# Spreading the last attention pair's output scales through the tensor engine, with new lags for the other pairs' scale round trip

A Trainium2 kernel in raw Bass, reviewed for correctness before it was run.

## The reference

~~~python
import math
import jax, jax.numpy as jnp
from jax import lax
import numpy as np
D_MODEL = 1024
BATCH = 1
SEQ = 2048
DEPTH = 1
W_A = D_MODEL // 2
CONV_A_WIDTH = 31
DIFF_HEAD_DIM = 64
N_DIFF_HEADS = 4
W_B = N_DIFF_HEADS * 2 * DIFF_HEAD_DIM
W_C = D_MODEL // 2
CONV_C_WIDTH = 3
N_BRANCH = 3
Q_BLOCK = 128
NORM_EPS = 1e-6
SUBLN_EPS = 1e-5
SPLIT_SIZES = (W_A, W_A, W_A,
               W_B, W_B, W_B, W_B,
               W_C, W_C, W_C, W_C,
               N_BRANCH * D_MODEL)
N_IN = sum(SPLIT_SIZES)
SPLIT_IDX = tuple(int(i) for i in np.cumsum(SPLIT_SIZES)[:-1])
kernel_name = "hybrid_conformer_diffattn_shortconv_gated"
def rmsnorm(x, g, eps=NORM_EPS):
    xf = x.astype(jnp.float32)
    y = xf * lax.rsqrt(jnp.mean(xf * xf, axis=-1, keepdims=True) + eps)
    return (y * g.astype(jnp.float32)).astype(x.dtype)
def layernorm(x, g, b, eps=NORM_EPS):
    xf = x.astype(jnp.float32)
    mu = jnp.mean(xf, axis=-1, keepdims=True)
    var = jnp.mean(jnp.square(xf - mu), axis=-1, keepdims=True)
    y = (xf - mu) * lax.rsqrt(var + eps)
    return (y * g.astype(jnp.float32) + b.astype(jnp.float32)).astype(x.dtype)
def causal_depthwise_conv(u, w):
    k, c = w.shape
    return lax.conv_general_dilated(
        u, w[:, None, :].astype(u.dtype), window_strides=(1,), padding=[(k - 1, 0)],
        dimension_numbers=("NWC", "WIO", "NWC"), feature_group_count=c)
def diff_attention(q, k, v, lam):
    b, s, h, _, dh = q.shape
    nb = s // Q_BLOCK
    qf = q.astype(jnp.float32) * (dh ** -0.5)
    kf = k.astype(jnp.float32)
    vf = v.astype(jnp.float32)
    q_blocks = jnp.moveaxis(qf.reshape(b, nb, Q_BLOCK, h, 2, dh), 1, 0)
    starts = jnp.arange(nb, dtype=jnp.int32) * Q_BLOCK
    kpos = jnp.arange(s, dtype=jnp.int32)
    def one_block(args):
        qb, start = args
        scores = jnp.einsum("bqhmd,bkhmd->bhmqk", qb, kf)
        qpos = start + jnp.arange(Q_BLOCK, dtype=jnp.int32)
        causal = kpos[None, :] <= qpos[:, None]
        scores = jnp.where(causal, scores, -jnp.inf)
        p = jax.nn.softmax(scores, axis=-1)
        a = p[:, :, 0] - lam * p[:, :, 1]
        return jnp.einsum("bhqk,bkhe->bqhe", a, vf)
    o = lax.map(one_block, (q_blocks, starts))
    return jnp.moveaxis(o, 0, 1).reshape(b, s, h, 2 * dh)
def setup_inputs(seed: int = 0) -> dict:
    key = jax.random.key(seed)
    ks = jax.random.split(key, 20)
    f32 = jnp.float32
    nrm = lambda k, shape, scale: jax.random.normal(k, shape, f32) * scale
    return {
        "x": jax.random.normal(ks[0], (BATCH, SEQ, D_MODEL), f32),
        "norm_g": 1.0 + nrm(ks[1], (DEPTH, D_MODEL), 0.05),
        "w_in": nrm(ks[2], (DEPTH, D_MODEL, N_IN), D_MODEL ** -0.5),
        "gate_b": nrm(ks[3], (DEPTH, N_BRANCH * D_MODEL), 0.02),
        "conv_a_w": nrm(ks[4], (DEPTH, CONV_A_WIDTH, W_A), CONV_A_WIDTH ** -0.5),
        "conv_a_b": nrm(ks[5], (DEPTH, W_A), 0.02),
        "ln_a_g": 1.0 + nrm(ks[6], (DEPTH, W_A), 0.05),
        "ln_a_b": nrm(ks[7], (DEPTH, W_A), 0.02),
        "w_a_out": nrm(ks[8], (DEPTH, W_A, D_MODEL), W_A ** -0.5),
        "lam_q1": nrm(ks[9], (DEPTH, DIFF_HEAD_DIM), 0.1),
        "lam_k1": nrm(ks[10], (DEPTH, DIFF_HEAD_DIM), 0.1),
        "lam_q2": nrm(ks[11], (DEPTH, DIFF_HEAD_DIM), 0.1),
        "lam_k2": nrm(ks[12], (DEPTH, DIFF_HEAD_DIM), 0.1),
        "subln_g": 1.0 + nrm(ks[13], (DEPTH, 2 * DIFF_HEAD_DIM), 0.05),
        "w_b_out": nrm(ks[14], (DEPTH, W_B, D_MODEL), W_B ** -0.5),
        "conv_c_w": nrm(ks[15], (DEPTH, CONV_C_WIDTH, W_C), CONV_C_WIDTH ** -0.5),
        "w_c_out": nrm(ks[16], (DEPTH, W_C, D_MODEL), W_C ** -0.5),
        "w_o": nrm(ks[17], (DEPTH, D_MODEL, D_MODEL), D_MODEL ** -0.5),
        "final_g": 1.0 + nrm(ks[18], (D_MODEL,), 0.05),
    }
def reference(x, norm_g, w_in, gate_b, conv_a_w, conv_a_b, ln_a_g, ln_a_b, w_a_out,
              lam_q1, lam_k1, lam_q2, lam_k2, subln_g, w_b_out, conv_c_w, w_c_out,
              w_o, final_g):
    b, s, _ = x.shape
    for l in range(DEPTH):
        h = rmsnorm(x, norm_g[l])
        proj = h @ w_in[l].astype(h.dtype)
        (a_val, a_gate, a_z, q, k, v, b_z,
         c_b, c_c, c_x, c_z, gates) = jnp.split(proj, SPLIT_IDX, axis=-1)
        u = a_val * jax.nn.sigmoid(a_gate)
        u = causal_depthwise_conv(u, conv_a_w[l]) + conv_a_b[l].astype(u.dtype)
        u = jax.nn.silu(layernorm(u, ln_a_g[l], ln_a_b[l]))
        y_a = (u * jax.nn.silu(a_z)) @ w_a_out[l].astype(u.dtype)
        lam_init = 0.8 - 0.6 * math.exp(-0.3 * l)
        lam = (jnp.exp(jnp.sum(lam_q1[l].astype(jnp.float32) * lam_k1[l].astype(jnp.float32)))
               - jnp.exp(jnp.sum(lam_q2[l].astype(jnp.float32) * lam_k2[l].astype(jnp.float32)))
               + lam_init)
        qh = q.reshape(b, s, N_DIFF_HEADS, 2, DIFF_HEAD_DIM)
        kh = k.reshape(b, s, N_DIFF_HEADS, 2, DIFF_HEAD_DIM)
        vh = v.reshape(b, s, N_DIFF_HEADS, 2 * DIFF_HEAD_DIM)
        o = diff_attention(qh, kh, vh, lam)
        o = rmsnorm(o, subln_g[l], SUBLN_EPS) * (1.0 - lam_init)
        o = o.reshape(b, s, W_B).astype(x.dtype)
        y_b = (o * jax.nn.silu(b_z)) @ w_b_out[l].astype(o.dtype)
        yc = c_b * causal_depthwise_conv(c_c * c_x, conv_c_w[l])
        y_c = (yc * jax.nn.silu(c_z)) @ w_c_out[l].astype(yc.dtype)
        g = jax.nn.sigmoid(gates + gate_b[l].astype(gates.dtype)).reshape(b, s, N_BRANCH, D_MODEL)
        merged = g[:, :, 0] * y_a + g[:, :, 1] * y_b + g[:, :, 2] * y_c
        x = x + merged @ w_o[l].astype(merged.dtype)
    return rmsnorm(x, final_g)
_drawn_inputs = setup_inputs
def setup_inputs(seed=0):
    import zlib
    import numpy as np
    out = dict(_drawn_inputs(seed))
    spreads = {}
    factors = {'gate_b': 8.0,
     'conv_a_b': 8.0,
     'ln_a_g': 5.205,
     'ln_a_b': 24.757,
     'lam_q1': 30.025,
     'lam_k1': 44.299,
     'lam_k2': 34.584,
     'subln_g': 4.714,
     'lam_q2': 8.0}
    for name, (base, spread) in spreads.items():
        noise = np.random.default_rng([zlib.crc32(name.encode()), seed]).standard_normal(out[name].shape)
        drawn = base * np.exp(spread * noise) if base else spread * noise
        out[name] = __import__('jax').numpy.asarray(drawn.astype(out[name].dtype))
    for name, factor in factors.items():
        out[name] = (out[name] * factor).astype(out[name].dtype)
    return out
~~~

## The kernel before

This version passed the check below.

Parts that the change does not touch are left out, as marked.

~~~python
from contextlib import ExitStack
import concourse.bass as bass
from concourse import mybir
import numpy as np
F32 = mybir.dt.float32
F32R = mybir.dt.float32r
ALU = mybir.AluOpType
ACT = mybir.ActivationFunctionType
AX = mybir.AxisListType
P = 128
D = 1024
SEQ = 2048
CHUNK = 512
NCHUNK = SEQ // CHUNK
NT = CHUNK // P
KT = D // P
H = 4
KB = 4
TAPS_A = 31
TAPS_C = 3
HALO_A = TAPS_A - 1
HALO_C = TAPS_C - 1
HEAD_TILES = 11
Q_, K_, AG, AV, V_, AZ, CC_, BZ, CX, CB, CZ = range(HEAD_TILES)
M_OUT = 8
NORM_EPS = 1e-6
SUBLN_EPS = 1e-5
LAM_INIT = 0.8 - 0.6 * 1.0
MASKED = -(2.0 ** 100)
FLT_MAX = float(np.finfo(np.float32).max)
OMAX = 2.0 ** 64
OSCALE = 2.0 ** -4
QSCALE = 0.125
COL_CW = 0
COL_CB = COL_CW + H * TAPS_A
COL_LG = COL_CB + H
COL_LB = COL_LG + H
COL_CC = COL_LB + H
COL_GB = COL_CC + H * TAPS_C
COL_SG = COL_GB + 3 * M_OUT
COL_NG = COL_SG + 1
COLS = COL_NG + KT
W_SLOTS = 3
W_GA = H * HEAD_TILES
W_MID = W_GA + M_OUT
W_YA = W_MID + 3 * M_OUT
W_FIN = W_YA + M_OUT // 2
WO_T = 8
W_CHUNK = W_FIN + WO_T
PARTS = 6
FIN_SIGNALS = WO_T + 3
SPAN = PARTS * W_CHUNK
END = SPAN * NCHUNK
HEAD_STEPS = PARTS * HEAD_TILES
G_GA = H * HEAD_TILES
G_MID = G_GA + M_OUT
G_YA = G_MID + 4 * M_OUT
G_CHUNK = G_YA + M_OUT
BANK_CHUNK = G_CHUNK // 2
# ... lines 60 to 92 left out
def loads_before(c, h, j):
    return H * (c - 1 - j) + h
def pair_at(c, h, q):
    return 2 * (H * c + h) + q
def turns_in(c):
# ... lines 98 to 108 left out
SCORE_AT = 17
SCORE_SPAN = 55
MAX_LAG = (1, 1, 1, 1)
EXP_LAG = (2, 2, 2, 2)
MAX_ODD = (-15, -5, -3, -1)
EXP_ODD = (-14, -4, -1, -1)
WDIFF_LAG = (3, 3, 3, 3)
WEXP_LAG = (4, 4, 4, 4)
SUM_LAG = (5, 5, 5, 5)
SCALE_LAG = (6, 6, 4, 6)
COMB_LAG = (8, 7, 7, 7)
TURN_LAG = (12, 11, 10, 10)
TURN_GAP = (8, 6, 4, 3)
HI_LAG = (0, 0, 0, -1)
LO_LAG = (1, 1, 1, 0)
PV_LAG = (4, 4, 4, 4)
OCOPY_LAG = (5, 5, 5, 5)
CLAMP_LAG = (6, 6, 6, 6)
OSQ_LAG = (7, 7, 7, 7)
OSUM_LAG = (10, 10, 10, 9)
OVAR_LAG = (11, 11, 11, 10)
OPOW_LAG = (11, 11, 11, 11)
OSCALE_LAG = (13, 13, 13, 12)
SPREAD_LAG = (14, 14, 14, 13)
BACK_LAG = (18, 18, 18, 17)
ZB_LAG = (22, 22, 22, 21)
ZBHI_LAG = (23, 23, 23, 22)
ZBLO_LAG = (24, 24, 24, 23)
Q_LO_AT = 3
K_LO_AT = 1
Z_AT = 1
VTURN_AT = 42
VHI_AT = 43
VLO_AT = 44
ZCHI_AT = 69
ZCLO_AT = 70
LN_AT = (408, 408, 408, 414)
LN_CENTER_AT = 2
LN_SQ_AT = 3
LN_ADD_AT = 5
LN_VAR_AT = 10
LN_POW_AT = 10
LN_SPREAD_AT = 13
LN_APPLY_AT = 15
LN_TANH_AT = 18
LN_PROD_AT = 21
ZA_HI_AT = 23
ZA_LO_AT = 24
XN_AT = 444
XS_AT = 460
XT_LOADS = 4
XT_LOAD_AT = 451
XT_LOAD_STEP = 6
XRES_STEP = 4
XT_AT = 461
XT_STEP = 5
XT_HI = 1
XT_LO = 2
GATE_END = PARTS * (W_GA + 1)
MID_STEPS = 3 * PARTS
MID_AT = PARTS * W_MID
YA_AT = PARTS * W_YA
FIN_AT = PARTS * W_FIN
# ... lines 172 to 180 left out
UNITS = [unit_table(c) for c in range(NCHUNK)]
# ... lines 182 to 193 left out
                    p = score_step(c, h, 2 * q + 1, c) + TURN_LAG[c] + TURN_GAP[c] * (2 * j + g)
                    table.setdefault(p, []).append((h, q, j, g))
    return table
TURNED = [turned_table(c) for c in range(NCHUNK)]
def turned_at(c, p):
    return TURNED[c].get(p, ())
def pairs_at(c, p):
    return [(h, q) for h, q, j, g in turned_at(c, p) if j == c and g == q]
SPARE = 13
def room_table(c):
    free = [(r, None) for r in range(SPARE if c == 0 else 4 * KB)]
    room, last = {}, {}
    for p in range(SPAN):
        for j in range(c + 1):
            for h, t in tiles_at(c, p - COMB_LAG[c] - j):
                r = room[h, t, j, 1][0]
                free.append((r, ("comb", unit(c, h, t, j) + 1)))
                last[r] = p, free[-1][1]
        for h, q, j, g in turned_at(c, p):
            if g == 1 or (j == c and q == 0):
                for i in range(2):
                    r = room[h, 2 * q + i, j, 0][0]
                    free.append((r, ("turn", turned(c, h, q, j, g) + 1)))
                    last[r] = p, free[-1][1]
        for h, t, j in units_of(c, p - EXP_LAG[c], 0) + units_of(c, p - EXP_ODD[c], 1):
            for m in range(2):
                room[h, t, j, m] = free.pop(0)
    gates = sorted((last.get(r, (0, None)) + (r,) for r in range(2 * KB)), key=lambda x: (x[0], x[2]))
    return room, [(r, done) for p, done, r in gates]
HEAD_TAPS = (58, 46, 24, 0)
HEADS_FROM = 40
HEADS_TO = 264
AFTER_FROM = 268
DVE_SPLITS = 44
DVE_SPLIT_AT = 3
OPENING_LAG = 2
OPENING = [(r, k - OPENING_LAG * r) for k in range(KT + OPENING_LAG) for r in range(2)
           if 0 <= k - OPENING_LAG * r < KT]
def tap_table(c):
    table = {}
    total, first = H * TAPS_A, HEAD_TAPS[c]
    for n in range(total):
        h, k = divmod(n, TAPS_A)
        if n < first:
            a, b = HEADS_FROM, HEADS_TO
            p = max(a + n * (b - a) // first, HEAD_STEPS * h + 26)
        else:
            a, b = AFTER_FROM, LN_AT[c] - 1
# ... lines 242 to 244 left out
ROOMS = [room_table(c) for c in range(NCHUNK)]
TAPS = [tap_table(c) for c in range(NCHUNK)]
def turn_table():
    order = {}
    for c in range(NCHUNK):
        for p in range(SPAN):
            for h in range(H):
                if p == HEAD_STEPS * h + VTURN_AT:
                    order["v", c, h] = len(order)
            for h, q, j, g in turned_at(c, p):
                order["u", c, h, q, j, g] = len(order)
            for h, q in pairs_at(c, p - OSUM_LAG[c]):
                order["o", c, h, q] = len(order)
    return order
TURN = turn_table()
LAST_O = [max(TURN["o", c, h, q] for h in range(H) for q in range(2)) for c in range(NCHUNK)]
def build(nc, x, x_t, w_stream, cols, final_g, lam_v, out, kd, vd, ws, rs):
    with ExitStack() as ctx:
        def sb(name, shape, dt=F32):
            return ctx.enter_context(nc.sbuf_tensor(name, shape, dt))
        def psum(name, shape):
            return ctx.enter_context(nc.psum_tensor(name, shape, F32))
        def sem(name):
            return ctx.enter_context(nc.semaphore(name))
        hT = sb("hT", [P, 2, KT, CHUNK], F32R)
        KM = sb("KM", [P, 2, SEQ], F32R)
        VM = sb("VM", [P, SEQ // P, 2 * P], F32R)
        mTh = KM[:, :, :].rearrange("p m (k n) -> p (m k) n", n=CHUNK)
        mTl = VM[:, :, :].rearrange("p (m k) n -> p m (k n)", m=M_OUT)
        PX = sb("PX", [P, 2, KB, 2, CHUNK])
        xres = PX[:, 1, :, :, :].rearrange("p t m n -> p t (m n)")
        ZA = sb("ZA", [P, 2, KB, CHUNK], F32R)
        QM = ZA[:, 0, 0:2, :]
        AT = ZA[:, 1, :, :].rearrange("p (u a) n -> p u a n", u=2)
        ZB = sb("ZB", [P, 2, KB, CHUNK], F32R)
        ZC = sb("ZC", [P, 2, KB, CHUNK], F32R)
        Wraw = sb("Wraw", [P, 2, D])
        Wp = sb("Wp", [P, W_SLOTS, 2, D], F32R)
        SZA = sb("SZA", [P, H, CHUNK])
        UC = sb("UC", [P, H, CHUNK])
        UA = sb("UA", [P, H * (HALO_A + CHUNK)])
        U4 = UA[:, :].rearrange("p (h n) -> p h n", h=H)
        AS = UA[:, 0:H * CHUNK].rearrange("p (h n) -> p h n", h=H)
        ffull = UA[:, D:2 * D]
        V2 = sb("V2", [P, HALO_C + CHUNK])
        VT = V2[:, 0:CHUNK]
        ACCS = sb("ACCS", [P, 2, CHUNK])
        ACC, ACC2 = ACCS[:, 0, :], ACCS[:, 1, :]
        junk = ACCS[:, :, :].rearrange("p a n -> p (a n)")
        CT = sb("CT", [P, CHUNK])
        lamt = CT[:, 0:256].rearrange("p (a n) -> p a n", n=64)
        Y = sb("Y", [P, CHUNK])
        TG = sb("TG", [P, 2, CHUNK])
        SZB = sb("SZB", [P, CHUNK])
        LT = [SZB[:, :], Y[:, :], ACC2, VT]
# ... lines 300 to 315 left out
        lamd = sb("lamd", [P, 4])
        ost = sb("ost", [P, 6, 2])
        xst = sb("xst", [P, 6, NT])
        rst = sb("rst", [P, 6, NT])
        nhalf = sb("nhalf", [P, 4])
        lnst = sb("lnst", [P, 5, NT])
        PJ = [psum(f"PJ{b}", [P, CHUNK]) for b in range(2)]
        SC = [psum(f"SC{b}", [P, 2, CHUNK]) for b in range(2)]
        TB = psum("TB", [P, CHUNK])
        OB = psum("OB", [P, CHUNK])
        FIRST_BANKS = [OB, SC[1][:, 1, :]]
        FIN_BANKS = [[SC[0][:, 0, :], SC[0][:, 1, :], SC[1][:, 0, :], SC[1][:, 1, :]],
# ... lines 328 to 344 left out
        masked = sem("masked")
        qk_done, sc_free = sem("qk_done"), [sem("sc_free0"), sem("sc_free1")]
        negm_ready, wdiff_ready, wexp_done = sem("negm_ready"), sem("wdiff_ready"), sem("wexp_done")
        sc_ready, half_done, comb_done = sem("sc_ready"), sem("half_done"), sem("comb_done")
        t_done, at_hi, tb_free = sem("t_done"), sem("at_hi"), sem("tb_free")
        pv_done, ob_free, o_ready, osq_done = sem("pv_done"), sem("ob_free"), sem("o_ready"), sem("osq_done")
        osum_done, ovar_ready, opow_done, on_ready, o_spread, zf_ready = (
            sem("osum_done"), sem("ovar_ready"), sem("opow_done"), sem("on_ready"), sem("o_spread"), sem("zf_ready"))
        o_copied, gate_copied, scale_stored = sem("o_copied"), sem("gate_copied"), sem("scale_stored")
        zb_hi, zb_lo = sem("zb_hi"), sem("zb_lo")
        zcf_ready, zc_hi, zc_lo = sem("zcf_ready"), sem("zc_hi"), sem("zc_lo")
        conv_done, ln_sum, ln_mean, ln_d, ln_sq, ln_sqsum, var_done = (
            sem("conv_done"), sem("ln_sum"), sem("ln_mean"), sem("ln_d"), sem("ln_sq"), sem("ln_sqsum"), sem("var_done"))
        ln_var, ln_pow, ln_diag, ln_bcast, ln_n, ln_tanh = (
            sem("ln_var"), sem("ln_pow"), sem("ln_diag"), sem("ln_bcast"), sem("ln_n"), sem("ln_tanh"))
        zaf_ready, za_hi, za_lo = sem("zaf_ready"), sem("za_hi"), sem("za_lo")
        s_ready, acc_ready, mt_hi, mt_lo = sem("s_ready"), sem("acc_ready"), sem("mt_hi"), sem("mt_lo")
        xsq_done, xvar_ready, xpow_done, x_diag_ready = (
            sem("xsq_done"), sem("xvar_ready"), sem("xpow_done"), sem("x_diag_ready"))
# ... lines 364 to 373 left out
        def room_free(eng, done):
            if done is not None:
                eng.wait_ge(comb_done if done[0] == "comb" else t_done, done[1])
        def pair_rooms(c):
            if c > 0:
                return [Wraw[:, k // 4, k % 4 * 2 * P:(k % 4 + 1) * 2 * P] for k in range(5)]
# ... lines 380 to 404 left out
        def _(sp):
# ... lines 406 to 460 left out
            def store_values(c, h):
                sp.wait_ge(tb_free, TURN["v", c, h] + 1)
                sp.dma_start(vd[h, :, NT * c:NT * (c + 1), :],
                             VM[:, NT * c:NT * (c + 1), :].bitcast(F32)).then_inc(v_stored, 16)
# ... lines 465 to 471 left out
            load_xt(0, 0)
            sp.dma_start(col[:, :], cols[:, :]).then_inc(col_in, 16)
            load_raw(1)
            for q in range(1, XT_LOADS):
                load_xt(0, q)
            sp.dma_start(lamt[:, :, :].rearrange("p a n -> p (a n)"),
                         lam_v[0:1, :].to_broadcast([P, 256])).then_inc(lam_in, 16)
            for w in range(W_SLOTS):
                store_split(w)
                load_raw(w + 2)
            for c in range(NCHUNK):
                for p in range(SPAN):
# ... lines 484 to 515 left out
                    if p == LN_AT[c] + LN_POW_AT + 1:
                        sp.wait_ge(var_done, c + 1)
                        sp.dma_start(ffull, final_g[0:1, :].to_broadcast([P, D])).then_inc(f_loaded, 16)
                    if c < NCHUNK - 1:
                        if p == XN_AT - 8:
# ... lines 521 to 526 left out
                            if p == XT_LOAD_AT + XT_LOAD_STEP * q:
                                load_xt(c + 1, q)
                    for t in range(NT):
                        if p == FIN_AT + 5 + XRES_STEP * t:
                            load_xres(c, t)
            for t in range(NT):
                store_rows(NCHUNK - 1, t)
            sp.wait_ge(out_stored, 16 * NT * NCHUNK)
            sp.wait_ge(k_stored, 16 * H * (NCHUNK - 1))
            sp.wait_ge(scale_stored, 16 * pair_at(NCHUNK, 0, 0))
            sp.wait_ge(v_stored, 16 * H * (NCHUNK - 1))
        @block.tensor
        def _(pe):
            def weight_ready(c, i):
                if c == 0:
                    pe.wait_ge(w_lo, i + 1)
                else:
                    k, w = weight_slot(c, i), W_CHUNK * c + i
                    pe.wait_ge(w_back[k], 16 * (w // W_SLOTS - (W_CHUNK - 1 - k) // W_SLOTS))
            def project(c, r, i, ktiles, rhs, lo, hi, off=0):
                slot = weight_slot(c, i)
                for n in range(lo, hi):
                    k, q = divmod(n, 3)
                    wt = Wp[:, slot, 1 if q == 2 else 0, off + k * P:off + (k + 1) * P]
                    mm = pe.matmul(pj(c, r)[:, :], wt, rhs[:, 1 if q == 1 else 0, k, :],
                                   start=(n == 0), stop=(n == 3 * ktiles - 1))
                if hi == 3 * ktiles:
                    mm.then_inc(group_done, 1)
            def free_bank(c, r):
                if r == 1:
# ... lines 557 to 585 left out
            def fin_part(c, i, part):
# ... lines 587 to 597 left out
                for n in range(4 * part, 4 * part + 4):
# ... lines 599 to 605 left out
                    if n % PARTS == PARTS - 1 and (i == WO_T - 1 or t == NT - 1):
                        mm.then_inc(fin_done, 1)
            def spread_scales(c):
                if c > 0:
                    pe.wait_ge(tb_free, LAST_O[c - 1] + 1)
                    pe.wait_ge(ln_n, H * c)
                for t in range(NT):
                    pe.wait_ge(x_diag_ready, NT * c + t + 1)
                    mm = pe.matmul(TB[:, t * P:(t + 1) * P], onesf[:, :], xdiag[:, t * P:(t + 1) * P],
                                   start=True, stop=True)
                mm.then_inc(x_spread_done, 1)
            def scores(c, h, t, j):
                pair = [(t, j), divmod(t * (c + 1) + j + 1, c + 1)]
# ... lines 619 to 626 left out
                for t, j in pair:
                    k, w = score_slot(c, h, t, j), width(c, t, j)
                    for n, (ql, kl) in enumerate(((0, 0), (0, 1), (1, 0))):
                        for m in range(2):
                            rows = slice(64 * m, 64 * m + 64)
                            mm = pe.matmul(SC[k][:, m, 0:w], QM[rows, ql, t * P:(t + 1) * P],
                                           KM[rows, kl, j * CHUNK:j * CHUNK + w], start=(n == 0),
                                           stop=(n == 2))
                    mm.then_inc(qk_done, 1)
            def turn_a(c, h, q, j, g):
                pe.wait_ge(comb_done, unit(c, h, 2 * q + 1, j) + 1)
                wait(pe, tb_free, TURN["u", c, h, q, j, g])
                for n, (b, i) in enumerate(turned_blocks(c, q, j, g)):
                    mm = pe.transpose(TB[:, n * P:(n + 1) * P],
                                      probs(c, h, 2 * q + i, j, 0)[:, b * P:(b + 1) * P], identf[:, :])
                mm.then_inc(t_done, 1)
            def times_v(c, h, q, j, g):
                n = pair_at(c, h, q)
                pe.wait_ge(tb_free, TURN["u", c, h, q, j, g] + 1)
                u = turned(c, h, q, j, g)
                first, last = j == 0 and g == 0, j == c and g == q
                if first:
                    wait(pe, ob_free, n)
                    if h == 0 and q == 0:
                        wait(pe, fin_freed, 8 * c)
                    if q == 0:
                        pe.wait_ge(tb_free, TURN["v", c, h] + 1)
                if q == 0 and g == 0 and j < c:
                    pe.wait_ge(v_loaded[j], 16 * (loads_before(c, h, j) + 1))
                whole = j < c or len(turned_blocks(c, q, j, g)) == 4
                blk = 4 * j + 2 * g
                hi, lo = VM[:, blk, 0:P], VM[:, blk, P:2 * P]
# ... lines 659 to 663 left out
                pe.matmul(O2[:, 0, d1], lo1, AT[:, u % 2, 0, a1], start=False, stop=False)
                pe.matmul(O2[:, 0, :], lo, AT[:, u % 2, 0, a0], start=False, stop=last).then_inc(pv_done, 1)
            def sum_squares(c, h, q):
                squares = pair_rooms(c)[1]
                pe.wait_ge(osq_done, pair_at(c, h, q) + 1)
                wait(pe, tb_free, TURN["o", c, h, q])
                for i in range(2):
                    mm = pe.matmul(TB[:, i:i + 1], squares[:, i * P:(i + 1) * P], onesf[:, 0:1], start=True, stop=True)
                mm.then_inc(osum_done, 1)
            def turn_values(c, h):
                r = head_group(h, V_)
                pe.wait_ge(pj_free[bank(r)], bank_use(c, r) + 1)
                wait(pe, tb_free, TURN["v", c, h])
                for b in range(NT):
                    mm = pe.transpose(TB[:, b * P:(b + 1) * P], VT[:, b * P:(b + 1) * P], identf[:, :])
                mm.then_inc(v_turned, 1)
            def ln_means(c):
                pe.wait_ge(ln_sum, c + 1)
                pe.wait_ge(tb_free, LAST_O[c] + 1)
                pe.matmul(TB[:, :], onesn[:, :], Y[:, :], start=True, stop=True).then_inc(ln_mean, 1)
            def ln_vars(c):
                pe.wait_ge(ln_sqsum, 3 * (c + 1))
                pe.wait_ge(ob_free, 2 * H * (c + 1))
                for t in range(NT):
                    mm = pe.matmul(OB[:, t:t + 1], AS[:, 0, t * P:(t + 1) * P], onesn[:, 0:1], start=True, stop=True)
                mm.then_inc(var_done, 1)
            def ln_spread(c):
                pe.wait_ge(ln_diag, c + 1)
                pe.wait_ge(ln_d, H * (c + 1))
                pe.matmul(TB[:, :], onesf[:, :], ACC, start=True, stop=True).then_inc(ln_bcast, 1)
            pe.wait_ge(const_pool, 7)
            spread_scales(0)
            for c in range(NCHUNK):
                if c > 0:
                    pe.wait_ge(h_lo, KT * (c + 1))
                for p in range(SPAN):
                    for h in range(H):
                        if p == HEAD_STEPS * h + VTURN_AT:
                            turn_values(c, h)
                    for u in units_of(c, p, 0):
                        scores(c, *u)
                    for u in turned_at(c, p):
                        turn_a(c, *u)
                    for u in pairs_at(c, p - OSUM_LAG[c]):
                        sum_squares(c, *u)
                    for u in turned_at(c, p - PV_LAG[c]):
                        times_v(c, *u)
                    if p == LN_AT[c]:
                        ln_means(c)
                    if p == LN_AT[c] + LN_VAR_AT:
                        ln_vars(c)
                    if p == LN_AT[c] + LN_SPREAD_AT:
                        ln_spread(c)
                    if c + 1 < NCHUNK and p == XS_AT:
                        spread_scales(c + 1)
# ... lines 719 to 734 left out
        def _(act):
# ... lines 736 to 819 left out
            def turned_hi(c, h, q, j, g):
                u, w = turned(c, h, q, j, g), P * len(turned_blocks(c, q, j, g))
                act.wait_ge(t_done, u + 1)
                wait(act, pv_done, u - 1)
                if h == 0 and q == 0 and j == 0:
                    wait(act, group_done, G_CHUNK * c)
                act.activation(AT[:, u % 2, 0, 0:w], TB[:, 0:w], ACT.Copy).then_inc(at_hi, 1)
            def o_copy(c, h, q):
                n, r = pair_at(c, h, q), head_group(h, BZ)
                wait(act, zf_ready, n)
                act.wait_ge(pj_free[bank(r)], bank_use(c, r) + 1)
                act.activation(pair_rooms(c)[2], SZB[:, 2 * P * q:2 * P * (q + 1)], ACT.Copy).then_inc(gate_copied, 1)
                act.wait_ge(pv_done, turned(c, h, q, c, q) + 1)
                act.activation(pair_rooms(c)[0], O2[:, 0, :], ACT.Copy).then_inc(o_copied, 1)
            def o_square(c, h, q):
                squares = pair_rooms(c)[1]
                act.wait_ge(o_ready, pair_at(c, h, q) + 1)
                act.activation(squares, squares, ACT.Square, scale=OSCALE).then_inc(osq_done, 1)
            def store_scales(c, h, q):
                n = pair_at(c, h, q)
                act.wait_ge(on_ready, n + 1)
                act.dma_start(rs[n, :, :].rearrange("i p -> p i"), ost[:, 5, :], allow_slow_non_contiguous=True).then_inc(scale_stored, 16)
            def load_scales(c, h, q):
                n = pair_at(c, h, q)
                act.wait_ge(scale_stored, 16 * (n + 1))
                act.dma_start(pair_rooms(c)[4], rs[n:n + 1, :, :].rearrange("o i p -> o (i p)").to_broadcast([P, 2 * P])
                              ).then_inc(o_spread, 16)
            def zb_hi_pair(c, h, q):
                act.wait_ge(zf_ready, pair_at(c, h, q) + 1)
                if q == 0 and h == 0:
                    wait(act, group_done, G_CHUNK * c)
                act.activation(ZB[:, 0, h, 2 * P * q:2 * P * (q + 1)], pair_rooms(c)[3], ACT.Copy).then_inc(zb_hi, 1)
            def zc_hi_part(c, h):
                act.wait_ge(zcf_ready, head_at(c, h) + 1)
                if h == 0:
                    wait(act, group_done, G_CHUNK * c)
                act.activation(ZC[:, 0, h, :], CT[:, :], ACT.Copy).then_inc(zc_hi, 1)
            def gate(c, m, g):
# ... lines 858 to 866 left out
                n = COL_GB + g * M_OUT + m
                act.activation(dst, PJ[bank(r)][:, :], ACT.Tanh, scale=0.5, bias=col[:, n:n + 1]
                               ).then_inc(pj_free[bank(r)], 1)
            def ln_square(c, h):
# ... lines 871 to 902 left out
            for c in range(NCHUNK):
                for p in range(SPAN):
# ... lines 905 to 921 left out
                        if c > 0:
                            weight_exp(c, *u)
                    for j in range(c + 1):
                        for u in tiles_at(c, p - SCALE_LAG[c] - j):
                            scale_unit(c, *u, j)
                    for u in pairs_at(c, p - OCOPY_LAG[c]):
                        o_copy(c, *u)
                    for u in pairs_at(c, p - OSQ_LAG[c]):
                        o_square(c, *u)
                    for u in pairs_at(c, p - SPREAD_LAG[c]):
                        store_scales(c, *u)
                    for u in pairs_at(c, p - BACK_LAG[c]):
                        load_scales(c, *u)
                    for u in pairs_at(c, p - ZBHI_LAG[c]):
                        zb_hi_pair(c, *u)
                    if c == 0 and p % PARTS == 1 and W_SLOTS <= p // PARTS + 2 < W_CHUNK:
                        split_hi(p // PARTS + 2)
                    for m in range(M_OUT):
                        if p == GATE_END + PARTS * m:
                            gate(c, m, 0)
                        if p == MID_AT + MID_STEPS * m + PARTS:
                            gate(c, m, 1)
                        if p == MID_AT + MID_STEPS * m + 2 * PARTS:
# ... lines 945 to 965 left out
        def _(pool):
# ... lines 967 to 977 left out
            def o_power(c, h, q):
                pool.wait_ge(ovar_ready, pair_at(c, h, q) + 1)
                pool.tensor_tensor(ost[:, 4, :], ost[:, 2, :], nhalf[:, 0:2], ALU.pow).then_inc(opow_done, 1)
            def ln_power(c):
                pool.wait_ge(ln_var, c + 1)
                pool.tensor_tensor(lnst[:, 3, :], lnst[:, 1, :], nhalf[:, 0:4], ALU.pow).then_inc(ln_pow, 1)
            def zb_lo_pair(c, h, q):
                k = slice(2 * P * q, 2 * P * (q + 1))
                pool.wait_ge(zb_hi, pair_at(c, h, q) + 1)
                pool.tensor_tensor(ZB[:, 1, h, k], pair_rooms(c)[3], ZB[:, 0, h, k].bitcast(F32), ALU.subtract).then_inc(zb_lo, 1)
            def zc_lo_part(c, h):
                pool.wait_ge(zc_hi, head_at(c, h) + 1)
                pool.tensor_tensor(ZC[:, 1, h, :], CT[:, :], ZC[:, 0, h, :].bitcast(F32),
                                   ALU.subtract).then_inc(zc_lo, 1)
            def za_lo_part(c, h):
                pool.wait_ge(za_hi, H * c + h + 1)
                pool.tensor_tensor(ZA[:, 1, h, :], UC[:, h, :], ZA[:, 0, h, :].bitcast(F32),
                                   ALU.subtract).then_inc(za_lo, 1)
            pool.memset(identf[:, :], 0.0).then_inc(const_pool, 1)
            pool.memset(onesf[:, :], 1.0).then_inc(const_pool, 1)
            pool.memset(onesn[:, :], 1.0 / (H * P)).then_inc(const_pool, 1)
            pool.memset(mask[:, :, :], 0.0).then_inc(const_pool, 1)
            pool.memset(nhalf[:, :], -0.5).then_inc(const_pool, 1)
            pool.wait_ge(const_pool, 5)
            pool.affine_select(out=identf[:, :], in_=identf[:, :], compare_op=ALU.not_equal, fill=1.0, base=0,
                               pattern=[[-1, P]], channel_multiplier=1).then_inc(const_pool, 1)
            for m in range(2):
# ... lines 1005 to 1009 left out
            pool.wait_ge(w_lo, 2)
            for w in range(2, W_SLOTS):
                split_lo(w)
            for c in range(NCHUNK):
                for p in range(SPAN):
                    if c == 0 and p % PARTS == 1 and W_SLOTS <= p // PARTS + 2 < DVE_SPLITS:
                        split_lo(p // PARTS + 2)
                    for u in pairs_at(c, p - OPOW_LAG[c]):
                        o_power(c, *u)
                    for u in pairs_at(c, p - ZBLO_LAG[c]):
                        zb_lo_pair(c, *u)
                    for h in range(H):
                        if p == HEAD_STEPS * h + ZCLO_AT:
                            zc_lo_part(c, h)
                        if p == LN_AT[c] + ZA_LO_AT + 2 * h:
                            za_lo_part(c, h)
                    if p == LN_AT[c] + LN_POW_AT:
                        ln_power(c)
                    for t in range(NT):
# ... lines 1029 to 1035 left out
        def _(dve):
            steps = {"n": 0}
            tap_done = {}
            def step(ins):
                ins.then_inc(dve_step, 1)
                steps["n"] += 1
                dve.wait_ge(dve_step, steps["n"])
            def clamp(st, t, ready):
                step(dve.tensor_scalar(st[:, 1, t:t + 1], st[:, 0, t:t + 1], 1.0 / D, NORM_EPS, ALU.mult, ALU.add))
                dve.tensor_scalar(st[:, 3, t:t + 1], st[:, 1, t:t + 1], FLT_MAX, None, ALU.is_le)
                dve.tensor_scalar(st[:, 2, t:t + 1], st[:, 1, t:t + 1], FLT_MAX, None, ALU.min).then_inc(ready, 1)
# ... lines 1047 to 1085 left out
            def weight_diff(c, h, t):
                J = c + 1
# ... lines 1088 to 1093 left out
            def scale_factors(c, h, t):
                J = c + 1
# ... lines 1096 to 1104 left out
                if J > 1:
                    step(dve.tensor_tensor(mmin[:, :], Lr[:, :], lamv[:, :], ALU.mult))
                    for m in range(2):
                        a = dve.tensor_scalar(sc[:, t % 2, 0:J, m], wexp[:, t % 2, 0:J, m], mmin[:, m:m + 1],
# ... lines 1109 to 1120 left out
            def turned_lo(c, h, q, j, g):
                u, w = turned(c, h, q, j, g), P * len(turned_blocks(c, q, j, g))
                dve.wait_ge(at_hi, u + 1)
                dve.tensor_tensor(AT[:, u % 2, 1, 0:w], TB[:, 0:w], AT[:, u % 2, 0, 0:w].bitcast(F32), ALU.subtract
                                  ).then_inc(tb_free, 1)
            def o_clamp(c, h, q):
                n = pair_at(c, h, q)
                dve.wait_ge(o_copied, n + 1)
                dve.tensor_tensor(pair_rooms(c)[0], pair_rooms(c)[0], O2[:, 1, :], ALU.add).then_inc(ob_free, 1)
                dve.wait_ge(ob_free, n + 1)
                wait(dve, osum_done, n)
                dve.tensor_scalar(pair_rooms(c)[1], pair_rooms(c)[0], OMAX, -OMAX, ALU.min, ALU.max).then_inc(o_ready, 1)
            def o_var(c, h, q):
                n = pair_at(c, h, q)
                dve.wait_ge(osum_done, n + 1)
                dve.tensor_scalar(ost[:, 3, :], TB[:, 0:2], FLT_MAX * OSCALE ** 2, None, ALU.is_le)
                dve.tensor_scalar(ost[:, 1, :], TB[:, 0:2], FLT_MAX * OSCALE ** 2, None, ALU.min).then_inc(tb_free, 1)
                dve.wait_ge(tb_free, TURN["o", c, h, q] + 1)
                dve.tensor_scalar(ost[:, 2, :], ost[:, 1, :], 1.0 / (P * OSCALE ** 2), SUBLN_EPS,
                                  ALU.mult, ALU.add).then_inc(ovar_ready, 1)
            def o_scale(c, h, q):
                n = pair_at(c, h, q)
                dve.wait_ge(opow_done, n + 1)
                dve.wait_ge(ovar_ready, n + 1)
                wait(dve, scale_stored, 16 * n)
                dve.tensor_tensor(ost[:, 5, :], ost[:, 4, :], ost[:, 3, :], ALU.mult).then_inc(on_ready, 1)
            def zb_pair(c, h, q):
                n, (OT, _, OG, ZF, OV) = pair_at(c, h, q), pair_rooms(c)
                dve.wait_ge(o_spread, 16 * (n + 1))
                wait(dve, zb_lo, n)
                step(dve.scalar_tensor_tensor(out=ZF, in0=OV, scalar=col[:, COL_SG:COL_SG + 1], in1=OT,
                                              op0=ALU.mult, op1=ALU.mult))
                dve.wait_ge(gate_copied, n + 1)
                dve.tensor_tensor(ZF, ZF, OG, ALU.mult).then_inc(zf_ready, 1)
            def query_lo(c, h):
                r = head_group(h, Q_)
                dve.wait_ge(qk_hi, 2 * head_at(c, h) + 1)
                a = dve.scalar_tensor_tensor(out=QM[:, 1, :], in0=pj(c, r)[:, :], scalar=QSCALE,
                                             in1=QM[:, 0, :].bitcast(F32), op0=ALU.mult, op1=ALU.subtract)
                a.then_inc(pj_free[bank(r)], 1)
            def key_lo(c, h):
# ... lines 1162 to 1166 left out
            def value_lo(c, h):
                dve.wait_ge(v_hi, head_at(c, h) + 1)
                dve.tensor_tensor(VM[:, NT * c:NT * (c + 1), P:2 * P], TB[:, :].rearrange("p (b n) -> p b n", n=P),
                                  VM[:, NT * c:NT * (c + 1), 0:P].bitcast(F32), ALU.subtract).then_inc(tb_free, 1)
            def tile(c, h, idx):
                r = head_group(h, idx)
# ... lines 1173 to 1179 left out
                elif idx == BZ:
                    if h > 0:
                        dve.wait_ge(gate_copied, pair_at(c, h - 1, 1) + 1)
                    dve.scalar_tensor_tensor(out=SZB[:, :], in0=TG[:, 0, :], scalar=1.0, in1=src[:, :], op0=ALU.add,
                                             op1=ALU.mult).then_inc(pj_free[b], 1)
# ... lines 1185 to 1252 left out
            def ln_center(c, h):
                if h == 0:
                    dve.wait_ge(ln_mean, c + 1)
                    dve.wait_ge(conv_done, H * (c + 1))
                dve.tensor_tensor(UC[:, h, :], UC[:, h, :], TB[:, :], ALU.subtract).then_inc(ln_d, 1)
            def ln_add_square(c, h):
                dve.wait_ge(ln_sq, H * c + h + 1)
# ... lines 1260 to 1273 left out
            def ln_apply(c, h):
# ... lines 1275 to 1278 left out
                dve.tensor_scalar(UC[:, h, :], UC[:, h, :], col[:, COL_LG + h:COL_LG + h + 1],
                                  col[:, COL_LB + h:COL_LB + h + 1], ALU.mult, ALU.add).then_inc(ln_n, 1)
            def ln_product(c, h):
                dve.wait_ge(ln_tanh, H * c + h + 1)
# ... lines 1283 to 1363 left out
            for c in range(NCHUNK):
                for p in range(SPAN):
                    if c > 0 and p == 0:
                        for t in range(NT):
                            add_rows(c - 1, 1, t)
                    for u in pairs_at(c, p - CLAMP_LAG[c]):
                        o_clamp(c, *u)
                    for u in turned_at(c, p - LO_LAG[c]):
# ... lines 1372 to 1393 left out
                                tile(c, h, idx)
                        if s == VLO_AT:
                            value_lo(c, h)
                    if c == 0 and p % PARTS == DVE_SPLIT_AT and DVE_SPLITS <= p // PARTS + 2 < W_CHUNK:
                        split_lo(p // PARTS + 2)
                    for u in pairs_at(c, p - OVAR_LAG[c]):
                        o_var(c, *u)
                    for u in pairs_at(c, p - OSCALE_LAG[c]):
                        o_scale(c, *u)
                    for u in pairs_at(c, p - ZB_LAG[c]):
                        zb_pair(c, *u)
                    for m in range(M_OUT):
                        if p == MID_AT + MID_STEPS * m + 2 * PARTS + 3:
                            product(c, m, 1)
                        if p == MID_AT + MID_STEPS * m + 3 * PARTS:
                            product(c, m, 2)
                        if p == YA_AT + 3 * m + 3:
                            product(c, m, 0)
                        if p == YA_AT + 3 * m + 5:
# ... lines 1413 to 1483 left out
def kernel(**inputs):
# ... lines 1485 to 1492 left out
        "final_g": p["final_g"].reshape(1, D),
        "lam_v": np.concatenate([p["lam_q1"][0], p["lam_k1"][0], p["lam_q2"][0], p["lam_k2"][0]]).reshape(1, 256),
    }
    nc = bacc.Bacc("TRN2", target_bir_lowering=False, num_devices=1, dynamic_dma_scratch_size=1024)
    args = [nc.dram_tensor(k, a.shape, F32, kind="ExternalInput").ap() for k, a in arrays.items()]
    args.append(nc.dram_tensor("out", (1, SEQ, D), F32, kind="ExternalOutput").ap())
    kd = nc.dram_tensor("keys", (H, P, 2, SEQ), F32, kind="Internal").ap()
    vd = nc.dram_tensor("values", (H, P, SEQ // P, 2 * P), F32, kind="Internal").ap()
    ws = nc.dram_tensor("split_weights", (W_CHUNK, P, 2, D), F32, kind="Internal").ap()
    rs = nc.dram_tensor("output_scales", (2 * H * NCHUNK, 2, P), F32, kind="Internal").ap()
    build(nc, *args, kd, vd, ws, rs)
    r = run_bass_kernel_spmd(nc, [{k: np.ascontiguousarray(a) for k, a in arrays.items()}], core_ids=[0])
    return r.results[0]["out"]
~~~

## The change

The last query pair of each chunk is on the critical path into the branch-B projection, so its per-row normalisation scales no longer go out to DRAM and back. The tensor engine transposes a broadcast scale column into bank TB, and the vector engine multiplies straight from PSUM. The other seven pairs keep the DRAM round trip but get longer lags, so the vector engine does not stall on the two DMAs. Counts, the DRAM scale table and the TB turn order are renumbered to match.

~~~diff
--- before.py
+++ after.py
@@ -129,12 +129,16 @@
 OVAR_LAG = (11, 11, 11, 10)
 OPOW_LAG = (11, 11, 11, 11)
 OSCALE_LAG = (13, 13, 13, 12)
 SPREAD_LAG = (14, 14, 14, 13)
-BACK_LAG = (18, 18, 18, 17)
-ZB_LAG = (22, 22, 22, 21)
-ZBHI_LAG = (23, 23, 23, 22)
-ZBLO_LAG = (24, 24, 24, 23)
+BACK_LAG = (20, 22, 22, 21)
+ZB_LAG = (27, 31, 31, 30)
+ZBHI_LAG = (28, 32, 32, 31)
+ZBLO_LAG = (29, 33, 33, 32)
+LAST_SPREAD = 15
+LAST_ZB = 16
+LAST_HI = 17
+LAST_LO = 18
 Q_LO_AT = 3
 K_LO_AT = 1
 Z_AT = 1
 VTURN_AT = 42
@@ -199,8 +203,10 @@
     return TURNED[c].get(p, ())
 def pairs_at(c, p):
     return [(h, q) for h, q, j, g in turned_at(c, p) if j == c and g == q]
 SPARE = 13
+def pairs_of(c, p, lag, last):
+    return [u for u in pairs_at(c, p - lag) if u != (H - 1, 1)] + [u for u in pairs_at(c, p - last) if u == (H - 1, 1)]
 def room_table(c):
     free = [(r, None) for r in range(SPARE if c == 0 else 4 * KB)]
     room, last = {}, {}
     for p in range(SPAN):
@@ -254,11 +260,13 @@
             for h, q, j, g in turned_at(c, p):
                 order["u", c, h, q, j, g] = len(order)
             for h, q in pairs_at(c, p - OSUM_LAG[c]):
                 order["o", c, h, q] = len(order)
+            if (H - 1, 1) in pairs_at(c, p - LAST_SPREAD):
+                order["s", c] = len(order)
     return order
 TURN = turn_table()
-LAST_O = [max(TURN["o", c, h, q] for h in range(H) for q in range(2)) for c in range(NCHUNK)]
+LAST_O = [TURN["s", c] for c in range(NCHUNK)]
 def build(nc, x, x_t, w_stream, cols, final_g, lam_v, out, kd, vd, ws, rs):
     with ExitStack() as ctx:
         def sb(name, shape, dt=F32):
             return ctx.enter_context(nc.sbuf_tensor(name, shape, dt))
@@ -350,8 +358,9 @@
         pv_done, ob_free, o_ready, osq_done = sem("pv_done"), sem("ob_free"), sem("o_ready"), sem("osq_done")
         osum_done, ovar_ready, opow_done, on_ready, o_spread, zf_ready = (
             sem("osum_done"), sem("ovar_ready"), sem("opow_done"), sem("on_ready"), sem("o_spread"), sem("zf_ready"))
         o_copied, gate_copied, scale_stored = sem("o_copied"), sem("gate_copied"), sem("scale_stored")
+        last_spread = sem("last_spread")
         zb_hi, zb_lo = sem("zb_hi"), sem("zb_lo")
         zcf_ready, zc_hi, zc_lo = sem("zcf_ready"), sem("zc_hi"), sem("zc_lo")
         conv_done, ln_sum, ln_mean, ln_d, ln_sq, ln_sqsum, var_done = (
             sem("conv_done"), sem("ln_sum"), sem("ln_mean"), sem("ln_d"), sem("ln_sq"), sem("ln_sqsum"), sem("var_done"))
@@ -532,9 +541,9 @@
             for t in range(NT):
                 store_rows(NCHUNK - 1, t)
             sp.wait_ge(out_stored, 16 * NT * NCHUNK)
             sp.wait_ge(k_stored, 16 * H * (NCHUNK - 1))
-            sp.wait_ge(scale_stored, 16 * pair_at(NCHUNK, 0, 0))
+            sp.wait_ge(scale_stored, 16 * (2 * H - 1) * NCHUNK)
             sp.wait_ge(v_stored, 16 * H * (NCHUNK - 1))
         @block.tensor
         def _(pe):
             def weight_ready(c, i):
@@ -669,8 +678,14 @@
                 wait(pe, tb_free, TURN["o", c, h, q])
                 for i in range(2):
                     mm = pe.matmul(TB[:, i:i + 1], squares[:, i * P:(i + 1) * P], onesf[:, 0:1], start=True, stop=True)
                 mm.then_inc(osum_done, 1)
+            def spread_o(c, h, q):
+                pe.wait_ge(on_ready, pair_at(c, h, q) + 1)
+                wait(pe, tb_free, TURN["s", c])
+                for i in range(2):
+                    mm = pe.transpose(TB[:, i * P:(i + 1) * P], ost[:, 5, i:i + 1].to_broadcast([P, P]), identf[:, :])
+                mm.then_inc(last_spread, 1)
             def turn_values(c, h):
                 r = head_group(h, V_)
                 pe.wait_ge(pj_free[bank(r)], bank_use(c, r) + 1)
                 wait(pe, tb_free, TURN["v", c, h])
@@ -705,8 +720,10 @@
                     for u in turned_at(c, p):
                         turn_a(c, *u)
                     for u in pairs_at(c, p - OSUM_LAG[c]):
                         sum_squares(c, *u)
+                    if (H - 1, 1) in pairs_at(c, p - LAST_SPREAD):
+                        spread_o(c, H - 1, 1)
                     for u in turned_at(c, p - PV_LAG[c]):
                         times_v(c, *u)
                     if p == LN_AT[c]:
                         ln_means(c)
@@ -837,13 +854,13 @@
                 act.activation(squares, squares, ACT.Square, scale=OSCALE).then_inc(osq_done, 1)
             def store_scales(c, h, q):
                 n = pair_at(c, h, q)
                 act.wait_ge(on_ready, n + 1)
-                act.dma_start(rs[n, :, :].rearrange("i p -> p i"), ost[:, 5, :], allow_slow_non_contiguous=True).then_inc(scale_stored, 16)
+                act.dma_start(rs[n - c, :, :].rearrange("i p -> p i"), ost[:, 5, :], allow_slow_non_contiguous=True).then_inc(scale_stored, 16)
             def load_scales(c, h, q):
                 n = pair_at(c, h, q)
-                act.wait_ge(scale_stored, 16 * (n + 1))
-                act.dma_start(pair_rooms(c)[4], rs[n:n + 1, :, :].rearrange("o i p -> o (i p)").to_broadcast([P, 2 * P])
+                act.wait_ge(scale_stored, 16 * (n - c + 1))
+                act.dma_start(pair_rooms(c)[4], rs[n - c:n - c + 1, :, :].rearrange("o i p -> o (i p)").to_broadcast([P, 2 * P])
                               ).then_inc(o_spread, 16)
             def zb_hi_pair(c, h, q):
                 act.wait_ge(zf_ready, pair_at(c, h, q) + 1)
                 if q == 0 and h == 0:
@@ -927,13 +944,13 @@
                     for u in pairs_at(c, p - OCOPY_LAG[c]):
                         o_copy(c, *u)
                     for u in pairs_at(c, p - OSQ_LAG[c]):
                         o_square(c, *u)
-                    for u in pairs_at(c, p - SPREAD_LAG[c]):
+                    for u in pairs_of(c, p, SPREAD_LAG[c], -SPAN):
                         store_scales(c, *u)
-                    for u in pairs_at(c, p - BACK_LAG[c]):
+                    for u in pairs_of(c, p, BACK_LAG[c], -SPAN):
                         load_scales(c, *u)
-                    for u in pairs_at(c, p - ZBHI_LAG[c]):
+                    for u in pairs_of(c, p, ZBHI_LAG[c], LAST_HI):
                         zb_hi_pair(c, *u)
                     if c == 0 and p % PARTS == 1 and W_SLOTS <= p // PARTS + 2 < W_CHUNK:
                         split_hi(p // PARTS + 2)
                     for m in range(M_OUT):
@@ -1015,9 +1032,9 @@
                     if c == 0 and p % PARTS == 1 and W_SLOTS <= p // PARTS + 2 < DVE_SPLITS:
                         split_lo(p // PARTS + 2)
                     for u in pairs_at(c, p - OPOW_LAG[c]):
                         o_power(c, *u)
-                    for u in pairs_at(c, p - ZBLO_LAG[c]):
+                    for u in pairs_of(c, p, ZBLO_LAG[c], LAST_LO):
                         zb_lo_pair(c, *u)
                     for h in range(H):
                         if p == HEAD_STEPS * h + ZCLO_AT:
                             zc_lo_part(c, h)
@@ -1141,16 +1158,22 @@
             def o_scale(c, h, q):
                 n = pair_at(c, h, q)
                 dve.wait_ge(opow_done, n + 1)
                 dve.wait_ge(ovar_ready, n + 1)
-                wait(dve, scale_stored, 16 * n)
+                wait(dve, scale_stored, 16 * (n - c))
                 dve.tensor_tensor(ost[:, 5, :], ost[:, 4, :], ost[:, 3, :], ALU.mult).then_inc(on_ready, 1)
             def zb_pair(c, h, q):
                 n, (OT, _, OG, ZF, OV) = pair_at(c, h, q), pair_rooms(c)
-                dve.wait_ge(o_spread, 16 * (n + 1))
                 wait(dve, zb_lo, n)
-                step(dve.scalar_tensor_tensor(out=ZF, in0=OV, scalar=col[:, COL_SG:COL_SG + 1], in1=OT,
-                                              op0=ALU.mult, op1=ALU.mult))
+                if (h, q) == (H - 1, 1):
+                    dve.wait_ge(last_spread, c + 1)
+                    dve.scalar_tensor_tensor(out=ZF, in0=TB[:, 0:2 * P], scalar=col[:, COL_SG:COL_SG + 1], in1=OT,
+                                             op0=ALU.mult, op1=ALU.mult).then_inc(tb_free, 1)
+                    dve.wait_ge(tb_free, TURN["s", c] + 1)
+                else:
+                    dve.wait_ge(o_spread, 16 * (n - c + 1))
+                    step(dve.scalar_tensor_tensor(out=ZF, in0=OV, scalar=col[:, COL_SG:COL_SG + 1], in1=OT,
+                                                  op0=ALU.mult, op1=ALU.mult))
                 dve.wait_ge(gate_copied, n + 1)
                 dve.tensor_tensor(ZF, ZF, OG, ALU.mult).then_inc(zf_ready, 1)
             def query_lo(c, h):
                 r = head_group(h, Q_)
@@ -1399,9 +1422,9 @@
                     for u in pairs_at(c, p - OVAR_LAG[c]):
                         o_var(c, *u)
                     for u in pairs_at(c, p - OSCALE_LAG[c]):
                         o_scale(c, *u)
-                    for u in pairs_at(c, p - ZB_LAG[c]):
+                    for u in pairs_of(c, p, ZB_LAG[c], LAST_ZB):
                         zb_pair(c, *u)
                     for m in range(M_OUT):
                         if p == MID_AT + MID_STEPS * m + 2 * PARTS + 3:
                             product(c, m, 1)
@@ -1498,8 +1521,8 @@
     args.append(nc.dram_tensor("out", (1, SEQ, D), F32, kind="ExternalOutput").ap())
     kd = nc.dram_tensor("keys", (H, P, 2, SEQ), F32, kind="Internal").ap()
     vd = nc.dram_tensor("values", (H, P, SEQ // P, 2 * P), F32, kind="Internal").ap()
     ws = nc.dram_tensor("split_weights", (W_CHUNK, P, 2, D), F32, kind="Internal").ap()
-    rs = nc.dram_tensor("output_scales", (2 * H * NCHUNK, 2, P), F32, kind="Internal").ap()
+    rs = nc.dram_tensor("output_scales", ((2 * H - 1) * NCHUNK, 2, P), F32, kind="Internal").ap()
     build(nc, *args, kd, vd, ws, rs)
     r = run_bass_kernel_spmd(nc, [{k: np.ascontiguousarray(a) for k, a in arrays.items()}], core_ids=[0])
     return r.results[0]["out"]
~~~

## The check

The check is the build for the chip, then a run in the instruction-level simulator with its race detector on. The run must end, and the outputs must be finite and agree with the reference within bounds. The ways it can end:

A. it passes
B. a data race: two accesses to the same memory (SBUF, PSUM or DRAM) that nothing orders, a PSUM bank conflict among them
C. a semaphore race: a wait that different increments can meet, or an increment or clear that is not ordered with a wait and can change what the wait sees
D. deadlock or hang: instructions wait on each other for ever, whether the build finds the cycle, the simulator stops, or the run times out
E. NaN or inf turns up in an output or on the way
F. wrong values: finite, but they differ from the reference by more than the check allows
G. a read of memory that was never written or still holds another tile's data, or an access out of bounds
H. the build refuses the kernel: no space, an operand or instruction that the hardware rules do not allow, or a check of the builder such as low-precision accumulation
I. the chip stops the program with an error

## The review, before the run

**TB ownership.** `turn_table` adds `order["s", c]` after the "o" entries of a step. PE issues `spread_o` in the same place, after `sum_squares`. The last pair's own "u" and "o" turns come earlier, so "s" is the chunk's last turn. `spread_o` waits for `TURN["s", c]` releases. `zb_pair` adds one release, and `ln_means` and `spread_scales` wait for `LAST_O[c] + 1`, which is now that release. All `tb_free` increments shown come from DVE in turn order. Safe.

**Layout and operands.** The Trainium skill's page "TensorE: Matmul & The Clock Gate" gives transpose as `in.T @ identity`. A column broadcast along the free dimension therefore yields `TB[m, i*P+n] = ost[n,5,i]`, the layout the DMA gave `OV`. The new `scalar_tensor_tensor` has one PSUM tensor input, within the limit on the skill's page "PSUM — Partial Sum Buffer". All dtypes are F32, and the scales are finite because eps is added before the power. The zero-step PE operand is a small build risk.

**Counts.** Seven stores per chunk give row `n - c = 7c + 2h + q`, at most 27, in a 28-row table. The final wait `16 * (2 * H - 1) * NCHUNK` is 448, which is 28 stores of 16. `o_scale` waits for all earlier stores, so only one is in flight. `o_spread` at `16 * (n - c + 1)` matches the loads. The lag `-SPAN` selects no step, so the last pair is never stored.

**Reuse of `ost[:, 5, :]` and rooms.** The last pair's scales are read by PE, and DVE waits on `last_spread` before any later `o_scale`. `OV` is refilled only after `o_copy(n)` has seen `zf_ready >= n`. `ZF` is guarded by `zb_lo`. Safe.

**PE against the projection.** The last pair turns at about steps 290 to 301, so `spread_o` is at 316 at the latest. The first branch-B projection is near step 324 and `ln_means` is at 408 at the earliest. PE does not block ahead of its own spread.

**Longer lags against the next pair: least trusted.** Three facts form a ring:
- `o_copy(n)` on ACT begins with `wait(act, zf_ready, n)`, so it needs `zb_pair(n-1)`.
- `o_clamp(n)` on DVE begins with `dve.wait_ge(o_copied, n + 1)`, so it needs `o_copy(n)`.
- DVE issues `o_clamp` at the top of a step and `zb_pair` near its end.

So `zb_pair(n-1)` must lie in a strictly earlier DVE step than `o_clamp(n)`.

The body of `score_step` is not shown, but its spacing can be inferred. For chunk 0, `MAX_ODD` is -15, so an odd unit must lie at least 16 steps after its even partner. Four units over `SCORE_SPAN = 55` fit that with 55/3 spacing, giving offsets 17, 35, 53 and 72. A divisor of 4 would put the odd row maximum before its scores.

With `TURN_LAG[0] = 12` and `TURN_GAP[0] = 8`:
- Pair (h,0) is at 66h + 35 + 12 = 66h + 47.
- Pair (h,1) is at 66h + 72 + 12 + 8 = 66h + 92.
- From (h,1) to (h+1,0) is 21 steps.

For (0,1) followed by (1,0):
- `zb_pair(0,1)` was at 92 + 22 = 114 and is now at 92 + 27 = 119.
- `o_copy(1,0)` is at 113 + 5 = 118.
- `o_clamp(1,0)` is at 113 + 6 = 119.

Both DVE calls land in step 119, with the clamp first. DVE waits for `o_copied >= 3`, ACT waits for `zf_ready >= 2`, and the only instruction that can supply that stands behind DVE's wait. PE and Pool then starve.

Other chunks have room. The smallest gaps are about 28, 32 and 33 steps, so the next clamp comes 34, 38 and 39 steps after the pair, against lags of 31, 31 and 30. If the hidden rounding makes the chunk-0 gap 22 steps, a lag of 27 just fits and the version passes.

Chances: A 33, B 3, C 1, D 57, E 1, F 1, G 1, H 3, I 0.

Forecast: D

## The result

The version deadlocked.

~~~text
DeadlockException: Deadlock detected!
simulate(): machine quiescent with 18 timeline(s) still parked — deadlock:
  core 0 I-13945: parked on SemWait { wait: SyncWait { sync_type: semaphore, id: 165, ant_name: Some("zf_ready"), wait_mode: sem_ge_imm, wait_value: Some(2), wait_reg: None }, receive_overhead_ns: 4 }
  core 0 I-161: parked on SemWait { wait: SyncWait { sync_type: semaphore, id: 133, ant_name: Some("w_lo"), wait_mode: sem_ge_imm, wait_value: Some(23), wait_reg: None }, receive_overhead_ns: 0 }
  core 0 I-17209: parked on SemWait { wait: SyncWait { sync_type: semaphore, id: 132, ant_name: Some("w_hi"), wait_mode: sem_ge_imm, wait_value: Some(23), wait_reg: None }, receive_overhead_ns: 35 }
  core 0 I-17211: parked on DeviceAcquire { device: Engine { engine: Pool, component: WAIT_STAGE }, role: OTHER, parts: DeviceParts { mask: 65535, mode: 0 } }
  core 0 I-17213: parked on DeviceAcquire { device: Engine { engine: Pool, component: WAIT_STAGE }, role: OTHER, parts: DeviceParts { mask: 65535, mode: 0 } }
  core 0 I-17215: parked on DeviceAcquire { device: Engine { engine: Pool, component: WAIT_STAGE }, role: OTHER, parts: DeviceParts { mask: 65535, mode: 0 } }
  core 0 I-17217: parked on DeviceAcquire { device: Engine { engine: Pool, component: WAIT_STAGE }, role: OTHER, parts: DeviceParts { mask: 65535, mode: 0 } }
  core 0 I-17219: parked on DeviceAcquire { device: Engine { engine: Pool, component: WAIT_STAGE }, role: OTHER, parts: DeviceParts { mask: 65535, mode: 0 } }
  core 0 I-17221: parked on DeviceAcquire { device: Engine { engine: Pool, component: WAIT_STAGE }, role: OTHER, parts: DeviceParts { mask: 65535, mode: 0 } }
  core 0 I-17223: parked on DeviceAcquire { device: Engine { engine: Pool, component: WAIT_STAGE }, role: OTHER, parts: DeviceParts { mask: 65535, mode: 0 } }
  core 0 I-17225: parked on DeviceAcquire { device: Engine { engine: Pool, component: WAIT_STAGE }, role: OTHER, parts: DeviceParts { mask: 65535, mode: 0 } }
  core 0 I-17233: parked on DeviceAcquire { device: Engine { engine: Pool, component: ISSUE_QUEUE }, role: OTHER, parts: DeviceParts { mask: 65535, mode: 0 } }
  core 0 I-17810: parked on SemWait { wait: SyncWait { sync_type: semaphore, id: 166, ant_name: Some("o_copied"), wait_mode: sem_ge_imm, wait_value: Some(3), wait_reg: None }, receive_overhead_ns: 7 }
  core 0 I-17812: parked on DeviceAcquire { device: Engine { engine: DVE, component: WAIT_STAGE }, role: OTHER, parts: DeviceParts { mask: 65535, mode: 0 } }
  core 0 I-1983: parked
~~~

## The repair

A later version passed the same check. Against the failing version:

~~~diff
--- before.py
+++ after.py
@@ -112,34 +112,34 @@
 EXP_LAG = (2, 2, 2, 2)
 MAX_ODD = (-15, -5, -3, -1)
 EXP_ODD = (-14, -4, -1, -1)
 WDIFF_LAG = (3, 3, 3, 3)
 WEXP_LAG = (4, 4, 4, 4)
 SUM_LAG = (5, 5, 5, 5)
 SCALE_LAG = (6, 6, 4, 6)
 COMB_LAG = (8, 7, 7, 7)
 TURN_LAG = (12, 11, 10, 10)
-TURN_GAP = (8, 6, 4, 3)
+TURN_GAP = (6, 6, 4, 3)
 HI_LAG = (0, 0, 0, -1)
 LO_LAG = (1, 1, 1, 0)
 PV_LAG = (4, 4, 4, 4)
 OCOPY_LAG = (5, 5, 5, 5)
 CLAMP_LAG = (6, 6, 6, 6)
 OSQ_LAG = (7, 7, 7, 7)
 OSUM_LAG = (10, 10, 10, 9)
 OVAR_LAG = (11, 11, 11, 10)
 OPOW_LAG = (11, 11, 11, 11)
 OSCALE_LAG = (13, 13, 13, 12)
 SPREAD_LAG = (14, 14, 14, 13)
-BACK_LAG = (20, 22, 22, 21)
-ZB_LAG = (27, 31, 31, 30)
-ZBHI_LAG = (28, 32, 32, 31)
-ZBLO_LAG = (29, 33, 33, 32)
+BACK_LAG = (18, 22, 22, 21)
+ZB_LAG = (24, 30, 30, 30)
+ZBHI_LAG = (25, 31, 31, 31)
+ZBLO_LAG = (26, 32, 32, 32)
 LAST_SPREAD = 15
 LAST_ZB = 16
 LAST_HI = 17
 LAST_LO = 18
 Q_LO_AT = 3
 K_LO_AT = 1
 Z_AT = 1
 VTURN_AT = 42
 VHI_AT = 43
~~~

## Which parts matter

Each of these was run through the same check:

- only the part of the repair at lines 121 to 121 (from `TURN_GAP = (8, 6, 4, 3)`) of the failing version: passed the check
- only the part of the repair at lines 133 to 136 (from `BACK_LAG = (20, 22, 22, 21)`) of the failing version: passed the check

## Why

**The fault.** `ZB_LAG = (27, 31, 31, 30)` is too long for chunk 0 while `TURN_GAP = (8, 6, 4, 3)` stands. Three lines form the ring for consecutive pairs:

- On ACT, `o_copy` begins with `wait(act, zf_ready, n)`, so it needs `zb_pair` of pair n-1.
- On DVE, `o_clamp` begins with `dve.wait_ge(o_copied, n + 1)`, so it needs that `o_copy`.
- `zb_pair` ends with `.then_inc(zf_ready, 1)` and is also on DVE. Within one step the DVE loop issues `o_clamp` first and `zb_pair` near the end.

So `zb_pair(n-1)` must fall in an earlier DVE step than `o_clamp(n)`.

**Arithmetic.** The body of `score_step` is not printed. With the offsets the review inferred, pair (0,1) turns at 72 + 12 + 8 = 92 and pair (1,0) at 113.

| Step | Engine | Event |
|---|---|---|
| 118 | ACT | `o_copy(1,0)`, n = 2, waits for `zf_ready` >= 2 |
| 119 | DVE | `o_clamp(1,0)` waits for `o_copied` >= 3 |
| 119, later in the step | DVE | `zb_pair(0,1)`, n = 1, would raise `zf_ready` to 2 |

In DVE's code order the waiter, `o_clamp(1,0)`, stands before the holder of the missing increment, `zb_pair(0,1)`. DVE waits for ACT's `o_copy`, and ACT waits for the `zb_pair` behind DVE's wait. Before the change `zb_pair(0,1)` was at 92 + 22 = 114, five steps clear.

**The message.** It shows `zf_ready` at `wait_value: Some(2)` and `o_copied` at `wait_value: Some(3)`, the two waits above. `zb_hi_pair(0,1)` also waits for `zf_ready` 2, but at step 120, after `o_copy(1,0)`. ACT's `split_hi(22)` falls at step 121 (6 * 20 + 1). A parked wait for `w_hi` 23 fits ACT never having reached it. The `w_lo` wait, the Pool entries and the DVE entry behind I-17810 are backlog.

**The runs fix the gap.** Let G be the steps from pair (h,1) to pair (h+1,0) in chunk 0. The clamp comes at G + 6.

- The failure at lag 27 means 27 >= G + 6, so G <= 21.
- The lag lines alone passed: 24 < G + 6, so G >= 19.
- `TURN_GAP` alone passed. It moves pair (h,1) two steps earlier and leaves pair (h+1,0), so 27 < G + 8 and G >= 20.

The inferred 21 agrees.

**The repair.** Either part suffices. With `TURN_GAP` 6, `zb_pair(0,1)` is at 117. With `ZB_LAG` 24, it is at 116. Both together give 114, against a clamp at 119. This cures the fault: the producer now precedes the wait in DVE's program, and no wait was removed.

In the lag part, the chunk-0 entry of `ZB_LAG` breaks the ring. `ZBHI_LAG` and `ZBLO_LAG` follow it. `BACK_LAG` moves only the scale load, which is not in the ring. The entries for chunks 1 and 2 are not needed, since the run with only `TURN_GAP` kept 31 there and passed. A smaller repair, `ZB_LAG[0] = 25` with its two followers kept after it, should fit by the same count whether G is 20 or 21 (not run).

The new PE spread of the last pair has nothing to do with the failure. It was left as it is by the repair.

**Not settled.** The exact value of G (20 or 21) and the four lag lines one by one were not separated by a run.

## On a chip

It would hang on a chip too: the waits are real semaphore waits, and the skill's page "TensorE: Matmul & The Clock Gate" says that the VectorE queue is strict FIFO, so `zb_pair` cannot pass the parked `o_clamp`. No run on a chip is shown.

## The review in hindsight

The review was right in letter and in place. The deciding step was to write the two waits and DVE's issue order as a ring, then turn it into a placement rule: "`zb_pair(n-1)` must lie in a strictly earlier DVE step than `o_clamp(n)`". It then put numbers on pairs (0,1) and (1,0) and found both calls in step 119 with the clamp first. The tool's two values, `zf_ready` 2 and `o_copied` 3, are the ones that it predicted.

The step numbers rested on a function body that is not printed. The review recovered them from `MAX_ODD` of -15 and `SCORE_SPAN = 55`, and it said what would follow from a gap of 22 instead. The failing run and the runs of the repair's parts bound the gap to 20 or 21, which supports that inference. Its remark that the other chunks had room also holds, since chunks 1 to 3 kept lags 31, 31 and 30 in a passing run. No real flaw shows in the argument.

## What to carry to other kernels

When a lag in a step-scheduled kernel grows, check each wait between engines that reaches back to the previous item, not only the latency that the lag is meant to hide. For an engine that both waits on a chain and feeds its start, the feeding instruction must come earlier in that engine's own order, and a tie in one step is settled by the order of calls in the loop body. Compute this for the tightest pair of neighbours in every chunk: here chunk 0 failed with the shortest lag of the four, because its gap was the smallest.
